# A change to a kernel

A Trainium2 kernel in raw Bass. Each change is traced through the code before it is run; then its result is given, and at the end why.

## The inputs

From the reference program:

~~~python
D_MODEL = 1024
BATCH = 1
SEQ = 256
DEPTH = 4
CHUNK = 64
N_MIXERS = 3
HEAD_DIM = 64
N_HEADS = D_MODEL // HEAD_DIM
D_FF = -(-8 * D_MODEL // (3 * 256)) * 256
RMS_EPS = 1e-6
ROPE_THETA = 10000.0
RW_DECAY_LORA = max(32, int(round(1.8 * D_MODEL ** 0.5 / 32)) * 32)
RW_AAA_LORA = max(32, int(round(1.8 * D_MODEL ** 0.5 / 32)) * 32)
RW_MV_LORA = max(32, int(round(1.3 * D_MODEL ** 0.5 / 32)) * 32)
RW_GATE_LORA = max(32, int(round(0.6 * D_MODEL ** 0.8 / 32)) * 32)
RW_GN_EPS = HEAD_DIM * 1e-5
SB_QBLOCK = 128
DS_TOPK_MAX = 256
DS_IDX_HEADS = 8
DS_IDX_DIM = 64
DS_QBLOCK = CHUNK
DS_IN_WIDTH = 3 * D_MODEL + DS_IDX_HEADS * DS_IDX_DIM + DS_IDX_DIM + DS_IDX_HEADS
N_RWKV = (DEPTH + 2) // 3
N_SB = (DEPTH + 1) // 3
N_DSA = DEPTH // 3
DEPTH_2 = 2
GRID_W = 64
CTX_LEN = 256
EPS = 1e-6
N_MOD = 9
D_FF_2 = 2816
CONV_A_W = 256
CONV_A_K = 3
SGU_W = 256
SGU_GROUPS = 4
SGU_GROUP_W = SGU_W // SGU_GROUPS
CHUNK_2 = 128
DA_HEADS = 4
DA_HEAD_DIM = 64
CONF_W = 256
def setup_inputs(seed=0):
    out = dict(first_inputs(seed))
    for name, value in second_inputs(seed + 1).items():
        if name != "x":
            out[name + "_2"] = value
    return out
def setup_inputs(seed=0):
    import zlib
    import numpy as np
    out = dict(_drawn_inputs(seed))
    spreads = {}
    factors = {'norm_mix': 3.098,
     'norm_ffn': 3.861,
     'rw_w1': 8.0,
     'rw_w2': 8.0,
     'rw_a0': 3.478,
     'rw_v0': 8.0,
     'rw_v1': 3.573,
     'rw_v2': 3.525,
     'rw_k_k': 5.325,
     'rw_k_a': 3.224,
     'rw_ln_w': 7.197,
     'rw_ln_b': 7.513,
     'ds_q_norm': 8.0,
     'ds_k_norm': 8.0,
     'norm_g_2': 4.588,
     'sgu_b_2': 56.1,
     'lam_p_2': 3.077,
     'subln_g_2': 200.0,
     'conf_db_2': 64.0,
     'conf_ln_g_2': 200.0,
     'conf_ln_b_2': 200.0,
     'final_g_2': 23.686}
    for name, (base, spread) in spreads.items():
        noise = np.random.default_rng([zlib.crc32(name.encode()), seed]).standard_normal(out[name].shape)
        drawn = base * np.exp(spread * noise) if base else spread * noise
        out[name] = jnp.asarray(drawn.astype(out[name].dtype))
    for name, factor in factors.items():
        out[name] = (out[name] * factor).astype(out[name].dtype)
    return out
~~~

## The kernel

This version passes the check below. Parts that the changes do not touch are left out, as marked.

~~~python
from contextlib import ExitStack, contextmanager
import numpy as np
import concourse.bass as bass
import concourse.mybir as mybir
F32 = mybir.dt.float32
F32R = mybir.dt.float32r
ACT = mybir.ActivationFunctionType
ALU = mybir.AluOpType
AX_X = mybir.AxisListType.X
P = 128
S = 256
TT = S // P
D = 1024
C = D // P
# ... lines 15 to 20 left out
NCH = S // CHUNK
# ... lines 22 to 30 left out
RING = 4
# ... lines 32 to 57 left out
    def after(self, eng, sem, n=1):
        have = self.at(eng, sem) + n
        self.start(eng, sem, have)
        if (sem, name_of(eng)) in self.turns:
            i, per = self.turns[sem, name_of(eng)]
            assert have > 0
            return i * per + have
        return have if have > 0 else None
# ... lines 66 to 72 left out
        for sem, k in per.items():
# ... lines 74 to 93 left out
    return Projection(name, C, [(w, 0, 0, 1, 0, operand)], by_chunk=True)
def pair(name, w_a, col_a, kc_a, w_b, col_b, kc_b, n_out, operand_a, operand_b):
    return Projection(name, n_out // P, [(w_a, col_a, 0, kc_a, 0, operand_a), (w_b, col_b, 0, kc_b, 1, operand_b)])
def constants():
# ... lines 98 to 131 left out
    for lv in range(6):
        b = 2 ** lv
        parts[f"upper{lv}"] = ((j // b) % 2 == 0) & (i // b == j // b + 1)
        parts[f"lower{lv}"] = ((i // b) % 2 == 0) & (j // b == i // b + 1)
# ... lines 136 to 162 left out
def build(nc, a, out, CONST_AT):
# ... lines 164 to 167 left out
    ADA_GROUPS = N_MOD * D // ADA_N
    ADA_FIRST = ADA_GROUPS - 4 * NCH
    ADA_SETS = 3
    with ExitStack() as ctx:
# ... lines 172 to 178 left out
        def sem(name):
            return ctx.enter_context(nc.semaphore(name))
# ... lines 181 to 206 left out
        W = []
# ... lines 208 to 237 left out
        after, repeat = counts.after, counts.repeat
# ... lines 239 to 260 left out
        ada_landed = [sem(f"ada_landed{i}") for i in range((ADA_SETS - 1) * RING)]
        hi_ready = sem("hi_ready")
        lo_ready = sem("lo_ready")
        panels_done = sem("panels_done")
        bank_free = sem("bank_free")
        operand_ready = sem("operand_ready")
        consts_set = sem("consts_set")
        vec_turned = sem("vec_turned")
        vec_ready = sem("vec_ready")
        x_turned = sem("x_turned")
        x_ready = sem("x_ready")
        squares_ready = sem("squares_ready")
        partial_squares = sem("partial_squares")
        last_square = sem("last_square")
        scaled_taken = sem("scaled_taken")
        gate_ready = sem("gate_ready")
        sums_ready = sem("sums_ready")
        std_ready = sem("std_ready")
        silu_ready = sem("silu_ready")
        hidden_ready = sem("hidden_ready")
        dve_step = sem("dve_step")
        act_step = sem("act_step")
        out_landed = sem("out_landed")
        head_in = sem("head_in")
        head_sums = sem("head_sums")
        head_taken = sem("head_taken")
        root_ready = sem("root_ready")
        lora_in = sem("lora_in")
        lora_mid = sem("lora_mid")
        lora_act = sem("lora_act")
        lora_out = sem("lora_out")
        lora_taken = sem("lora_taken")
        ada_rows = sem("ada_rows")
        ada_turned = sem("ada_turned")
        ada_ready = sem("ada_ready")
        direct_used = sem("direct_used")
        exp_ready = sem("exp_ready")
        decay_ready = sem("decay_ready")
        scan_in = sem("scan_in")
        gram_ready = sem("gram_ready")
        turned_ready = sem("turned_ready")
        turned_taken = sem("turned_taken")
        gram_taken = sem("gram_taken")
        inv_half = sem("inv_half")
        inv_half_taken = sem("inv_half_taken")
        inv_off = sem("inv_off")
        inv_taken = sem("inv_taken")
        rhs_ready = sem("rhs_ready")
        rhs_taken = sem("rhs_taken")
        sol_ready = sem("sol_ready")
        sol_taken = sem("sol_taken")
        chunk_out = sem("chunk_out")
# ... lines 313 to 318 stand in the diff
        exps_ready = sem("exps_ready")
        later_in = sem("later_in")
        later_ready = sem("later_ready")
        logit_ready = sem("logit_ready")
        att_ready = sem("att_ready")
        heads_out = sem("heads_out")
        heads_taken = sem("heads_taken")
        idx_ready = sem("idx_ready")
        idx_act = sem("idx_act")
        ds_squared = sem("ds_squared")
        ds_sums = sem("ds_sums")
        ds_roots = sem("ds_roots")
        idx_taken = sem("idx_taken")
        att_turned = sem("att_turned")
        att_turned_taken = sem("att_turned_taken")
        small_landed = sem("small_landed")
        small_ready = sem("small_ready")
        h_ready = sem("h_ready")
        hi_part = sem("hi_part")
        turn_in = sem("turn_in")
        turned_out = sem("turned_out")
        out_ready = sem("out_ready")
        ctx_landed = sem("ctx_landed")
        cond_ready = sem("cond_ready")
        lam_in = sem("lam_in")
        lam_sums = sem("lam_sums")
        lam_exp = sem("lam_exp")
        sgu_free = sem("sgu_free")
        sgu_landed = sem("sgu_landed")
        sgu_turned = sem("sgu_turned")
        sgu_copied = sem("sgu_copied")
        sgu_out = sem("sgu_out")
        glu_ready = sem("glu_ready")
        conf_ready = sem("conf_ready")
        conf_act = sem("conf_act")
        merged_step = sem("merged_step")
        da_scores = sem("da_scores")
        da_max = sem("da_max")
        da_exp = sem("da_exp")
        da_mix = sem("da_mix")
        da_turned = sem("da_turned")
        da_copied = sem("da_copied")
        da_out = sem("da_out")
        da_stored = sem("da_stored")
        da_sums = sem("da_sums")
        da_squared = sem("da_squared")
        da_banks = sem("da_banks")
        counts.start(nc.sync, lo_ready, -RING)
        counts.start(nc.tensor, bank_free, -RING)
        counts.start(nc.scalar, merged_step, -2)
        AH_v, AL_v = v3(AH, AW), v3(AL)
        A = (AH_v[:, :, 0:S], AL_v)
# ... lines 371 to 447 left out
        def steps_of(eng, g, per, step, peel=False, last_straight=False):
            full = g.steps // g.body
            first = 1 if peel or any(counts.at(eng, x) < 0 for x in per) else 0
            last = full - (1 if last_straight else 0)
            for s in range(first * g.body):
                step(s, s % g.body)
            if last - first > 1:
                with repeat(eng, last - first, per) as i:
                    for j in range(g.body):
                        step((i + first) * g.body + j, j)
                begin = last * g.body
# ... lines 459 to 495 left out
        def sp_panels(sp, name):
# ... lines 497 to 499 left out
            def step(s, j):
                for k in range(g.pps):
                    slot = (g.p0 + j * g.pps + k) % RING
                    if behind_direct and isinstance(s, int) and s * g.pps + k < RING:
                        last = int(order[at - 1].name[3:]) * ADA_GROUPS * RING + RING * (ADA_GROUPS - ADA_SETS)
                        sp.wait_ge(direct_used, last + s * g.pps + k + 1)
# ... lines 506 to 511 left out
        def pool_panels(pool, name):
            g = G[name]
            def step(s, j):
                for k, (_, _, _, nk, _, _) in enumerate(g.panels):
# ... lines 516 to 518 left out
                    pool.tensor_tensor(wlo[slot][:, 0:n], raw[slot][:, 0:n], whi[slot][:, 0:n],
                                                   ALU.subtract).then_inc(lo_ready, 1)
# ... lines 521 to 590 left out
        def dve_prepare(dve, host, s):
# ... lines 592 to 598 left out
            if (host, s) in FILL_AT:
# ... lines 600 to 604 left out
                def low(c):
                    dve.wait_ge(hi_part, after(dve, hi_part))
                    dve.scalar_tensor_tensor(u.lo(c), HALF_H[c % 2], u.shift(c), u.hi(c), ALU.add,
                                             ALU.subtract).then_inc(operand_ready, 1)
# ... lines 609 to 642 left out
        def dve_low_parts(dve, name, until):
            only_squares = FFN[name].gain is None
            for c in range(low_made[0], min(until, C - 1) if only_squares else until):
                dve.wait_ge(hi_part, after(dve, hi_part))
                if not only_squares:
                    dve.tensor_tensor(AL_v[:, c, :], SCALED, AH_v[:, c, 0:S], ALU.subtract).then_inc(operand_ready, 1)
# ... lines 649 to 655 left out
        def dve_shift_columns(dve, name):
# ... lines 657 to 662 left out
            dve.tensor_tensor(AH_v[:, :, S + 1:S + 2], m, AH_v[:, :, S:S + 1], ALU.subtract)
# ... lines 664 to 760 left out
        def take_copy(dve, dst, scale=None):
            def take(s, j, banks):
                o = dst[:, bass.ds(s * S, S)]
                if scale is None:
                    dve.tensor_copy(o, banks[0][:, 0:S]).then_inc(bank_free, 1)
                else:
                    dve.tensor_scalar(o, banks[0][:, 0:S], scale, None, ALU.mult).then_inc(bank_free, 1)
            return take
        def take_tokens(dve, dst):
            def take(s, j, banks):
                for tt in range(TT):
                    dve.tensor_copy(dst[:, tt, bass.ds(s * S, S)], banks[tt][:, 0:S]).then_inc(bank_free, 1)
            return take
        def take_residual(dve, x, gate=None):
            def take(s, j, banks):
                o = x[:, bass.ds(s * S, S)]
                if gate is None:
                    dve.tensor_tensor(o, o, banks[0][:, 0:S], ALU.add).then_inc(bank_free, 1)
                else:
                    dve.scalar_tensor_tensor(o, banks[0][:, 0:S], gate[:, bass.ds(s, 1)], o,
                                                          ALU.mult, ALU.add).then_inc(bank_free, 1)
            return take
        def split(dve, src, dst=None):
# ... lines 784 to 788 left out
            dve.tensor_tensor(lo[:, 0:n], src, hi[:, 0:n], ALU.subtract).then_inc(operand_ready, 1)
# ... lines 790 to 809 left out
        def dve_norm(dve, x, gain, h, shift=None, to_operand=True):
# ... lines 811 to 813 left out
            def rest(c):
# ... lines 815 to 817 left out
                if shift:
                    op = dve.scalar_tensor_tensor(AL[:, o], h[:, o], shift(c), AH_v[:, c, 0:S], ALU.add, ALU.subtract)
                else:
                    op = dve.tensor_tensor(AL[:, o], h[:, o], AH_v[:, c, 0:S], ALU.subtract)
# ... lines 822 to 891 left out
        def dve_ffn_explicit(dve, name):
            hidden = bank[5][:, 0:S]
            def take(s, j, banks):
                dve.wait_ge(silu_ready, after(dve, silu_ready))
                o = bass.ds(s * S, S)
                dve.tensor_tensor(hidden, silu[j % 2][:, :], banks[1][:, 0:S], ALU.mult).then_inc(bank_free, 2)
# ... lines 898 to 900 left out
                dve.tensor_tensor(HL[:, o], hidden, HH[:, o], ALU.subtract).then_inc(hidden_ready, 1)
# ... lines 902 to 904 left out
        def dve_ffn(dve, name):
# ... lines 906 to 917 left out
            def step(s, j):
                banks = [bank[(g.t0 + j * g.tiles + t) % RING] for t in range(g.tiles)]
                b = j % 2
                dve.wait_ge(panels_done, after(dve, panels_done))
                if f.shift is not None:
                    dve.tensor_reduce(offset[:, b:b + 1], banks[0][:, S:S + 2], AX_X, ALU.add)
                dve.tensor_tensor(bank[6][:, b * S:(b + 1) * S], banks[0][:, 0:S], RSTD[:, :], ALU.mult).then_inc(gate_ready, 1)
                dve.wait_ge(panels_done, after(dve, panels_done))
                if f.shift is not None:
                    dve.tensor_reduce(offset[:, 2:3], banks[1][:, S:S + 2], AX_X, ALU.add)
                dve.tensor_tensor(up, banks[1][:, 0:S], RSTD[:, :], ALU.mult).then_inc(bank_free, 2)
                dve.wait_ge(bank_free, after(dve, bank_free, 2))
                dve.wait_ge(silu_ready, after(dve, silu_ready))
                if f.shift is None:
                    op = dve.tensor_tensor(hidden, up, silu[b][:, :], ALU.mult)
                else:
                    op = dve.scalar_tensor_tensor(hidden, up, offset[:, 2:3], silu[b][:, :], ALU.add, ALU.mult)
                op.then_inc(dve_step, 1)
                dve.wait_ge(dve_step, after(dve, dve_step))
                o = bass.ds(s * S, S)
                dve.tensor_copy(HH[:, o], hidden).then_inc(dve_step, 1)
                dve.wait_ge(dve_step, after(dve, dve_step))
                dve.tensor_tensor(HL[:, o], hidden, HH[:, o], ALU.subtract).then_inc(hidden_ready, 1)
                dve.wait_ge(hidden_ready, after(dve, hidden_ready))
            counts.start(dve, bank_free, g.t0)
            steps_of(dve, g, {panels_done: 4, gate_ready: 0, silu_ready: 2, bank_free: 4, dve_step: 4, hidden_ready: 2}, step)
            dve.wait_ge(bank_free, tiles_of(f"{name}.up"))
        def pe_heads(pe, mat, src, chunks=C, first=4, ready=head_in):
            pe.wait_ge(ready, after(pe, ready))
            for c in range(chunks):
                mm = pe.matmul(bank[first + c // 2][:, (c % 2) * S:(c % 2 + 1) * S], mat, src[:, c * S:(c + 1) * S],
                               start=True, stop=True)
                if c % 2 or c == chunks - 1:
                    mm.then_inc(head_sums, 1)
        def dve_heads(dve, take, chunks=C, first=4):
            for c in range(0, chunks, 2):
                dve.wait_ge(head_sums, after(dve, head_sums))
                n = min(2, chunks - c) * S
                op = take(slice(c * S, c * S + n), bank[first + c // 2][:, 0:n])
            return op
        def act_inverse_root(act, t):
            act.activation(t, t, ACT.Ln).then_inc(act_step, 1)
            act.wait_ge(act_step, after(act, act_step))
            act.activation(t, t, ACT.Exp, scale=-0.5).then_inc(root_ready, 1)
        offset = sb("offset", 4)
        log_probe = sb("log_probe", 1)
        LAM = sb("LAM", 8)
        RW_H, RW_D, RW_XA, RW_XB, RW_R, RW_K, RW_A, RW_CUM, RW_G = W[0], W[1], W[2], CTX, W[3], W[4], W[6], W[7], W[8]
        RW_T, KEPT = W[8], LAM
        RW_Q, RW_P, RW_B, RW_Y, RW_BONUS = W[3], W[0], W[1], W[4], W[2]
        lora_wa, lora_g, lora_gv = silu[0], silu[1], hid
        WEND = sb("WEND", C * NCH)
        Q4 = 512
        GPQ = [CTX[:, k * 2 * Q4:(k + 1) * 2 * Q4].rearrange("p (c k t) -> p c k t", k=2, t=DH) for k in range(2)]
        PQ = front[:, :].rearrange("p (w n) -> p w n", w=4)[:, 0:4:3, :]
        BC = sb("BC", 2 * C * S, at=w_at[6])[:, :].rearrange("p (c n s t) -> p c n s t", n=NCH, s=2, t=CHUNK)
        work = [sb(f"scan{k}", Q4, at=l_at + k * Q4 * 4) for k in range(7)]
        IY, IX, IT, LOFF, RHS, TBC1, STATE = (t[:, :] for t in work)
        L_, VS, TBC = W[1][:, 0:Q4], [W[1][:, k * Q4:(k + 1) * Q4] for k in (1, 2)], [W[1][:, 3 * Q4:4 * Q4], TBC1]
        PAST = const("past")
        KK_MIN = 1e-24
        HALF = [slice(h * Q4 // 2, (h + 1) * Q4 // 2) for h in range(2)]
        INV_BANKS = [(bank[0], bank[3], bank[2]), (bank[1], bank[6], bank[4])]
        GRAM_BANKS = [(bank[5], bank[2]), (bank[6], bank[4])]
# ... lines 982 to 988 stand in the diff
        cond = sb("cond", C * 32)
        ada_tok = sb("ada_tok", ADA_N, at=a_at + C * AW * 4)
        both = [sb(f"both{l}", N_MOD * C * 2) for l in range(D2)]
        def rw_values(layer):
            return VF if layer == 0 else W[5]
        def lora_parts(layer):
            parts = [("w", RW_XB, lw1, L_W), ("a", RW_XB, la1, L_A)]
            if layer:
                parts.append(("v", RW_XA, lv1, L_V))
            return parts + [("g", RW_XB, lg1, L_G)]
        def sp_lora(sp, j):
            for t, w, n in ((lw1, "rw_w1", L_W), (la1, "rw_a1", L_A), (lg1, "rw_g1", L_G)):
                sp.dma_start(t[:, :].rearrange("p (c m) -> p c m", m=n),
                                            a[w][j].rearrange("(c p) m -> p c m", p=P)).then_inc(lora_landed, 16)
            sp.dma_start(lwa2[0:64, :], a["rw_w2"][j]).then_inc(lora_landed, 16)
            sp.dma_start(lwa2[64:128, :], a["rw_a2"][j]).then_inc(lora_landed, 16)
            sp.dma_start(lg2[:, :], a["rw_g2"][j][0:P, :]).then_inc(lora_landed, 16)
            sp.dma_start(lgv2[0:32, :], a["rw_g2"][j][P:L_G, :]).then_inc(lora_landed, 16)
            if j:
                sp.dma_start(lv1[:, :].rearrange("p (c m) -> p c m", m=L_V),
                                            a["rw_v1"][j - 1].rearrange("(c p) m -> p c m", p=P)).then_inc(lora_landed, 16)
                sp.dma_start(lgv2[32:64, :], a["rw_v2"][j - 1]).then_inc(lora_landed, 16)
        def pe_lora(pe, part, first=False):
            pe_lora_in(pe, part, first)
            pe_lora_out(pe, part)
        def pe_lora_in(pe, part, first=False):
            name, x, w1, n = part
            pe.wait_ge(lora_in, after(pe, lora_in))
            if not first:
                pe.wait_ge(lora_taken, after(pe, lora_taken, 4))
            base = {"w": 0, "a": 64, "v": 32, "g": 0}[name]
            m = min(n, P)
            w3 = w1[:, :].rearrange("p (c m) -> p c m", m=n)
            for c in range(C):
                mm = pe.matmul(bank[4][base:base + m, 0:S], w3[:, c, 0:m], x[:, c * S:(c + 1) * S],
                               start=c == 0, stop=c == C - 1)
            if n > P:
                for c in range(C):
                    mm = pe.matmul(bank[5][0:n - P, 0:S], w3[:, c, P:n], x[:, c * S:(c + 1) * S],
                                   start=c == 0, stop=c == C - 1)
            mm.then_inc(lora_mid, 1)
        def lora_banks(name):
            return bank[1:4] if name == "g" else bank[4:8]
        def pe_lora_out(pe, part, act_known=False):
            name = part[0]
            banks = lora_banks(name)
            if not act_known:
                pe.wait_ge(lora_act, after(pe, lora_act))
            for t in range(C):
                if t >= len(banks):
                    pe.wait_ge(lora_taken, after(pe, lora_taken))
                o, cols = banks[t % len(banks)][:, 0:S], slice(t * P, (t + 1) * P)
# ... lines 1041 to 1066 left out
        def act_lora_out(act, part, j):
            name = part[0]
            dst = {"w": RW_CUM, "a": RW_A, "v": RW_XA, "g": RW_G}[name]
            banks = lora_banks(name)
            for t in range(C):
                act.wait_ge(lora_out, after(act, lora_out))
                o, i = dst[:, t * S:(t + 1) * S], banks[t % len(banks)][:, 0:S]
# ... lines 1074 to 1126 left out
        def dve_entry(dve, layer):
# ... lines 1128 to 1137 left out
            for i in range(C + 2):
# ... lines 1139 to 1143 left out
                if 1 <= i <= C:
# ... lines 1145 to 1147 left out
                    dve.tensor_tensor(RW_D[:, o + 1:o + S], rw_h(c)[:, 0:S - 1], RW_H[:, o + 1:o + S],
                                      ALU.subtract).then_inc(dve_step, 1)
# ... lines 1150 to 1154 left out
                if i >= 2:
                    c = i - 2
                    dve.wait_ge(hi_part, after(dve, hi_part))
                    dve.tensor_tensor(AL_v[:, c, :], rw_mixed(c), AH_v[:, c, 0:S], ALU.subtract).then_inc(operand_ready, 1)
# ... lines 1159 to 1165 left out
        def act_rwkv(act, layer):
# ... lines 1167 to 1206 left out
            for ch in range(NCH):
# ... lines 1208 to 1214 left out
                for lv in range(1, 6):
                    for h, banks in zip(HALF, INV_BANKS):
                        act.wait_ge(inv_half, after(act, inv_half))
                        o, i = IT[:, h], banks[0][:, h]
                        if lv == 5:
                            o, i = blocks(o, lv, 1), blocks(i, lv, 1)
                        act.activation(o, i, ACT.Copy).then_inc(inv_half_taken, 1)
                    if lv == 2:
                        act.wait_ge(rhs_ready, after(act, rhs_ready))
                        act.activation(RHS, bank[5][:, :], ACT.Copy).then_inc(rhs_taken, 1)
                    if ch == 1 and lv < 5:
                        if lv == 1:
                            act.wait_ge(bonus_gated, after(act, bonus_gated))
                        for c in (2 * lv - 2, 2 * lv - 1):
                            cs = slice(c * S, (c + 1) * S)
                            op = act.activation(RW_G[:, cs], RW_G[:, cs], ACT.Copy, scale=vec("rw_ln_w", layer // 3, c))
                        if lv == 4:
                            op.then_inc(gate_scaled, 1)
                for h, banks in zip(HALF, INV_BANKS):
                    act.wait_ge(sol_ready, after(act, sol_ready))
                    for s, r in enumerate((slice(0, DH), slice(DH, P))):
                        act.activation(VS[s][r, h], banks[0][r, h], ACT.Copy, scale=-1.0).then_inc(sol_taken, 1)
                act_ada_rows(act, ADA_BANK, 4)
                for k, h in enumerate(HALF):
# ... lines 1239 to 1305 left out
        def blocks(t, lv, odd):
            return t.rearrange("p (m two w) -> p m two w", two=2, w=1 << lv)[:, :, odd, :]
        def pe_scan(pe, layer):
# ... lines 1309 to 1316 left out
            def fill():
                ch, v = visits[0] // VISITS, visits[0] % VISITS
                visits[0] += 1
                if v in ADA_VISITS:
                    if ch and v == 0:
                        pe.wait_ge(ada_ready, after(pe, ada_ready))
                    n = ADA_VISITS.index(v)
                    pe_ada_half(pe, ADA_FIRST + RING * ch + n // 2, n % 2, ADA_BANK)
                elif v == VISITS - 1:
                    pe_ada_turn(pe, ADA_BANK, 4)
            pe.wait_ge(scan_in, after(pe, scan_in))
            pe.wait_ge(ada_ready, after(pe, ada_ready))
            for ch in range(NCH):
# ... lines 1330 to 1333 left out
                last = ch == NCH - 1
# ... lines 1335 to 1338 left out
                def crossed(o, stat, mov, c):
                    for r, x in zip(SIDES, SIDES[::-1]):
                        mm = pe.matmul(sq(o, c, x), stat(c, r), mov(c, r), start=True, stop=True)
                    return mm
                def of(t):
                    return lambda c, r: tok(t, c, r)
                def eye(c, r):
                    return const("ident")[r, r]
                def keys(c, r):
                    return BC[r, c, ch].rearrange("p s t -> p (s t)")
                def queries(c, r):
                    return PQ[r, :, c * S + ch * CHUNK:c * S + (ch + 1) * CHUNK]
                def b_of(c, r):
                    return BC[r, c, ch, SIDES.index(r), :]
                for c in range(C):
                    mm = straight(bank[0], of(RW_P), b_of, c)
                    turn = crossed(bank[1], of(V), eye, c)
                for c in range(C // 2, C):
                    mm = crossed(bank[3], of(RW_P), b_of, c)
                mm.then_inc(gram_ready, 1)
                turn.then_inc(turned_ready, 1)
                if ch:
                    pe.wait_ge(y_taken, after(pe, y_taken))
                for h in range(2):
                    if ch:
                        pe.wait_ge(state_ready, after(pe, state_ready))
                    if ch and h:
                        pe.wait_ge(y_taken, after(pe, y_taken))
                    for c, r in halves[h]:
                        mm = pe.matmul(GRAM_BANKS[h][SIDES.index(r)][:, c % 4 * P:(c % 4 + 1) * P], keys(c, r), queries(c, r),
                                       start=True, stop=True)
                    mm.then_inc(gram_ready, 1)
                pe.wait_ge(turned_taken, after(pe, turned_taken))
                pe.wait_ge(gram_taken, after(pe, gram_taken))
                if not last:
                    for c, r in heads:
                        mm = pe.matmul(bank[1 - SIDES.index(r)][:, c * DH:(c + 1) * DH], keys(c, r), eye(c, r), start=True, stop=True)
                    mm.then_inc(turned_ready, 1)
                fill()
                for lv in range(1, 6):
                    fill()
                    pe.wait_ge(inv_taken, after(pe, inv_taken, 2))
                    if lv == 1 and not last:
                        pe.wait_ge(turned_taken, after(pe, turned_taken))
                    for k in range(C // 2):
                        for h, c in enumerate((k, k + C // 2)):
                            for r in SIDES:
                                o, y = sq(INV_BANKS[h][0], c, other(r) if h else r), sq(IY, c, r)
                                if lv == 5:
                                    o, y = blocks(o, lv, 1), blocks(y, lv, 1)
                                mm = pe.matmul(o, sq(LOFF, c, r), y, start=True, stop=True)
                    mm.then_inc(inv_half, 2)
                    fill()
                    fill()
# ... lines 1393 to 1398 stand in the diff
                            mm = pe.matmul(blocks(sq(INV_BANKS[h][1], c, r), lv, 1), sq(IX, c, x), blocks(sq(IT, c, x), lv, 1),
                                           start=True, stop=True)
                        return mm
                    def grow_x(h, c):
                        for r in SIDES:
# ... lines 1404 to 1426 stand in the diff
                        mm.then_inc(side_done, 1)
                    if lv == 2:
                        if ch:
                            pe.wait_ge(side_done, after(pe, side_done))
                        for c, r in heads:
                            x, s = other(r), SIDES.index(r)
                            mm = pe.matmul(sq(bank[5], c, r), GPQ[s][x, c, 0, :], sq(VS[s], c, x), start=not ch and c == 0, stop=c == C - 1)
                        mm.then_inc(rhs_ready, 1)
                pe.wait_ge(rhs_taken, after(pe, rhs_taken))
                for h in range(2):
                    fill()
                    pe.wait_ge(inv_taken, after(pe, inv_taken))
                    for c, r in halves[h]:
                        mm = pe.matmul(sq(INV_BANKS[h][0], c, r), sq(IY, c, r), sq(RHS, c, r), start=True, stop=True)
                    mm.then_inc(sol_ready, 1)
                firsts, lasts = (0, C // 2), (C // 2 - 1, C - 1)
                if ch:
                    for h in range(2):
                        for c, r in halves[h]:
                            mm = pe.matmul(sq(OUT_BANKS[h], c, r), sq(STATE, c, r), tok(RW_Q, c, r), start=c in firsts, stop=False)
                        mm.then_inc(side_done, 1)
                for h in range(2):
                    fill()
                    if ch:
                        pe.wait_ge(side_done, after(pe, side_done))
                    pe.wait_ge(sol_taken, after(pe, sol_taken, 2))
                    for c, r in halves[h]:
                        s = SIDES.index(r)
                        mm = pe.matmul(sq(OUT_BANKS[h], c, r), VS[s][:, c * DH:(c + 1) * DH], GPQ[s][:, c, 1, :],
                                       start=not ch and c in firsts, stop=c in lasts)
                    if not last:
                        for c, r in halves[h]:
                            s = SIDES.index(r)
                            mm = pe.matmul(sq(STATE_BANKS[h], c, r), TBC[s][:, c * DH:(c + 1) * DH], VS[s][:, c * DH:(c + 1) * DH],
                                           start=True, stop=True)
                    mm.then_inc(chunk_out, 1)
                fill()
            assert visits[0] == NCH * VISITS
            pe.wait_ge(ada_ready, after(pe, ada_ready))
        def pe_rwkv(pe, layer):
            parts = lora_parts(layer)
            pe_entry(pe, layer)
            if layer == 0:
                pe_small_tables(pe)
            pe.wait_ge(lora_landed, after(pe, lora_landed, 16 * (9 if layer else 7)))
            pe_lora(pe, parts[0], first=True)
            pe_panels(pe, f"rw{layer}.k")
            pe_lora(pe, parts[1])
            tile = pe_panels(pe, f"rw{layer}.v", by_hand=True)
            if layer:
                pe_lora_in(pe, parts[2])
            tile(0)
# ... lines 1479 to 1499 left out
            pe.wait_ge(centre_made, after(pe, centre_made))
            for p in range(4):
                if p % 2 == 0:
                    pe.wait_ge(head_in, after(pe, head_in))
                for c in range(2):
                    cs = slice((2 * p + c) * S, (2 * p + c + 1) * S)
                    mm = pe.matmul(CENTRED[p][:, c * S:(c + 1) * S], CENTRE[:, :], RW_Y[:, cs], start=True, stop=True)
                mm.then_inc(centred, 1)
            for p in range(4):
                pe.wait_ge(centre_squares, after(pe, centre_squares))
                for c in range(2):
                    cs = slice((2 * p + c) * S, (2 * p + c + 1) * S)
                    mm = pe.matmul(SPREAD[p][:, c * S:(c + 1) * S], const("headones"), RW_B[:, cs], start=True, stop=True)
                mm.then_inc(spread_ready, 1)
            pe.wait_ge(centred_taken, after(pe, centred_taken, 4))
            pe_first_tiles(pe, f"rw{layer}.out", FIRST_TILES)
            tile = pe_panels(pe, f"rw{layer}.out", by_hand=True, chunked=True)
            for s in range(FIRST_TILES, C):
                tile(s)
        def dve_scan(dve, layer):
            def masked(dst, src, mask):
                return dve.tensor_tensor(dst.rearrange("p (c t) -> p c t", t=DH), src.rearrange("p (c t) -> p c t", t=DH),
                                         const(mask).unsqueeze(1).to_broadcast([P, dst.shape[1] // DH, DH]), ALU.mult)
            def eye_minus(t):
                v = t.rearrange("p (c t) -> p c t", t=DH)
                return dve.scalar_tensor_tensor(v, v, -1.0, const("eye64").unsqueeze(1).to_broadcast([P, C, DH]),
                                                ALU.mult, ALU.add)
            wend = WEND[:, :].rearrange("p (c n) -> p c n", n=NCH)
            for ch in range(NCH):
                dve.wait_ge(gram_ready, after(dve, gram_ready))
                masked(L_, bank[0][:, :], "below")
                for h, b in zip(HALF, (bank[0], bank[3])):
                    op = masked(IX[:, h], b[:, h], "lower0")
                op.then_inc(gram_taken, 1)
                dve.wait_ge(gram_taken, after(dve, gram_taken))
                eye_minus(IX)
                for h in range(2):
                    dve.wait_ge(gram_ready, after(dve, gram_ready))
                    for s, r in enumerate((slice(0, DH), slice(DH, P))):
                        g = GRAM_BANKS[h][s][r, :].rearrange("p (c k t) -> p c k t", k=2, t=DH)[:, :, 0, :]
                        y = IY[r, HALF[h]].rearrange("p (c t) -> p c t", t=DH)
                        op = dve.tensor_tensor(y, g, const("upper0")[r, :].unsqueeze(1).to_broadcast([DH, C // 2, DH]), ALU.mult)
                op.then_inc(dve_step, 1)
                dve.wait_ge(dve_step, after(dve, dve_step))
                eye_minus(IY)
                for h in HALF:
                    masked(LOFF[:, h], L_[:, h], "lower1").then_inc(inv_taken, 1)
                for h in range(2):
                    for s in range(2):
                        g = GRAM_BANKS[h][s][:, :].rearrange("p (c t) -> p c t", t=P)
                        o = GPQ[s][:, h * C // 2:(h + 1) * C // 2].rearrange("p c k t -> p c (k t)")
                        dve.tensor_tensor(o, g, PAST.unsqueeze(1).to_broadcast([P, C // 2, P]), ALU.mult).then_inc(gram_taken, 1)
# ... lines 1552 to 1567 stand in the diff
                        for c in (2 * lv - 2, 2 * lv - 1):
                            cs = slice(c * S, (c + 1) * S)
                            op = dve.scalar_tensor_tensor(RW_BONUS[:, cs], RW_BONUS[:, cs], vec("rw_ln_b", layer // 3, c),
                                                          RW_G[:, cs], ALU.add, ALU.mult)
                        if lv == 4:
                            op.then_inc(bonus_gated, 1)
                            dve.wait_ge(bonus_gated, after(dve, bonus_gated))
                    elif ch == 0:
                        dve.scalar_tensor_tensor(CENTRE[:, :], const("headones"), -1.0 / DH, const("ident"),
                                                 ALU.mult, ALU.add).then_inc(centre_made, 1)
                for k, h in enumerate(HALF):
                    dve.wait_ge(chunk_out, after(dve, chunk_out))
                    cs = slice(k * C // 2, (k + 1) * C // 2)
                    if ch == NCH - 1:
                        continue
                    src = STATE_BANKS[k][:, h]
                    if ch:
                        dve.tensor_tensor(STATE[:, h], STATE[:, h], src, ALU.add).then_inc(dve_step, 1)
                        dve.wait_ge(dve_step, after(dve, dve_step))
                        src = STATE[:, h]
                    dve.tensor_tensor(STATE[:, h].rearrange("p (c t) -> p c t", t=DH), src.rearrange("p (c t) -> p c t", t=DH),
                                      wend[:, cs, ch:ch + 1].to_broadcast([P, C // 2, DH]), ALU.mult).then_inc(state_ready, 1)
                    dve.wait_ge(state_ready, after(dve, state_ready))
            dve.wait_ge(head_in, after(dve, head_in, 2))
        def dve_rwkv(dve, layer):
            j = layer // 3
            V = rw_values(layer)
            dve_entry(dve, layer)
            def mixed(k, dst):
                for c in range(C):
                    cs = slice(c * S, (c + 1) * S)
                    op = dve.scalar_tensor_tensor(dst[:, cs], RW_D[:, cs], vec("rw_mix", 6 * j + k, c), RW_H[:, cs],
                                                  ALU.mult, ALU.add)
                return op
            mixed(3, RW_XB).then_inc(lora_in, 1)
            dve.wait_ge(lora_in, after(dve, lora_in))
            mixed(1, RW_XA).then_inc(dve_step, 1)
            dve.wait_ge(dve_step, after(dve, dve_step))
            if layer == 0:
                dve_small_tables(dve)
            dve_take_r(dve, layer)
            split(dve, RW_XA)
            dve.wait_ge(lora_mid, after(dve, lora_mid))
            mixed(4, RW_XB).then_inc(lora_in, 1)
            dve.wait_ge(lora_in, after(dve, lora_in))
            op = mixed(2, RW_XA)
            if layer:
                op.then_inc(lora_in, 1)
                dve.wait_ge(lora_in, after(dve, lora_in))
            else:
                op.then_inc(dve_step, 1)
                dve.wait_ge(dve_step, after(dve, dve_step))
# ... lines 1620 to 1627 left out
            def blended_value(s, j, banks):
                o, first, ps = V[:, s * S:(s + 1) * S], VF[:, s * S:(s + 1) * S], banks[0][:, 0:S]
                dve.tensor_tensor(o, first, ps, ALU.subtract).then_inc(dve_step, 1)
# ... lines 1631 to 1691 left out
            def low(p):
                dve.wait_ge(hi_part, after(dve, hi_part))
                dve.tensor_tensor(OUTL[:, pairs[p]], SPREAD[p][:, :], OUTH[:, pairs[p]], ALU.subtract).then_inc(operand_ready, 2)
# ... lines 1695 to 1809 left out
        def dve_sb(dve, layer):
# ... lines 1811 to 1813 left out
            def masked(hd):
                b = hd % 4
                dve.wait_ge(exps_ready, after(dve, exps_ready))
                ps = bank[SB_BANK[b]][:, 0:SB_N]
                dve.scalar_tensor_tensor(SB_SP[b], ps, 0.0, SB_SP[b], ALU.max, ALU.add).then_inc(dve_step, 1)
                dve.wait_ge(dve_step, after(dve, dve_step))
                dve.tensor_tensor(SB_MASKED[b], SB_SP[b], const("earlier"), ALU.mult).then_inc(later_in, 1)
                dve.tensor_tensor(SB_LOG[hd % 8], ps, SB_SP[b], ALU.subtract).then_inc(dve_step, 1)
                dve.wait_ge(dve_step, after(dve, dve_step))
                dve.wait_ge(later_in, after(dve, later_in))
            def logits(hd):
                dve.wait_ge(later_ready, after(dve, later_ready))
                o = SB_LOG[hd % 8]
                dve.tensor_tensor(o, o, bank[6 + hd % 2][:, 0:SB_N], ALU.subtract).then_inc(logit_ready, 1)
# ... lines 1828 to 1831 left out
            def store(pair_):
# ... lines 1833 to 1837 left out
                dve.tensor_tensor(OUTL[:, cs], bank[c % 2][:, 0:S], OUTH[:, cs], ALU.subtract).then_inc(operand_ready, 1)
# ... lines 1839 to 1842 left out
            for st in range(G["sb.v"].steps):
                tile(st)
                if st == 1:
                    for hd in pairs[0]:
                        masked(hd)
            for g, pair_ in enumerate(pairs):
                for hd in pair_:
                    logits(hd)
                if g + 1 < len(pairs):
                    for hd in pairs[g + 1]:
                        masked(hd)
# ... lines 1854 to 2035 left out
        def dve_ds(dve, layer):
            dve_norm(dve, X, lambda c: vec("norm_mix", layer, c), W[0])
            def take_angles(dst, sine, gain=None, squared=False):
                def take(st, j, banks):
                    ps, cs = banks[0][:, 0:S], slice(st * S, (st + 1) * S)
# ... lines 2041 to 2166 left out
            def store(hd):
# ... lines 2168 to 2172 left out
                dve.tensor_tensor(OUTL[:, cs], bank[c % 2][:, 0:S], OUTH[:, cs], ALU.subtract).then_inc(operand_ready, 1)
# ... lines 2174 to 2323 left out
        def dve_lambda_out(dve, l):
            dve.wait_ge(lam_exp, after(dve, lam_exp))
            dve.tensor_tensor(LAM[:, 4:5], LAM[:, 1:2], LAM[:, 0:1], ALU.subtract).then_inc(dve_step, 1)
# ... lines 2327 to 2561 left out
        def pe_mix(pe, l, s):
# ... lines 2563 to 2603 left out
            score_at, _, turn_at, output_at, last = unit_steps(s)
            for n, b in enumerate(MERGE_ORDER[0:3]):
                tile = pe_panels(pe, f"{pre}.{b}out", by_hand=True)
                for st in range(C):
# ... lines 2608 to 2620 left out
                    if i == last + 1:
# ... lines 2622 to 2631 left out
        def act_mix(act, l, s):
# ... lines 2633 to 2676 left out
            score_at, _, turn_at, output_at, last = unit_steps(s)
            for n, b in enumerate(MERGE_ORDER[0:3]):
                tile = gated(b, by_hand=True)
                for st in range(C):
# ... lines 2681 to 2690 left out
                    if i == last:
                        act.wait_ge(da_stored, after(act, da_stored, NU))
                        act.activation(W[6][:, 0:4 * S], DO, ACT.Square).then_inc(da_squared, 1)
                    if i == last + 1:
# ... lines 2695 to 2708 left out
        def take_angles(dve, dst, sine):
            def take(st, j, banks):
                ps, cs = banks[0][:, 0:S], slice(st * S, (st + 1) * S)
# ... lines 2712 to 2714 left out
        def dve_mix(dve, l, s):
# ... lines 2716 to 2760 left out
            def take_ab(st, j, banks):
                o = AB[:, st * S:(st + 1) * S]
                if st in (4, 5):
                    dve.wait_ge(bank_free, ab.t0 + st - 1)
                    dve.tensor_tensor(o, banks[0][:, 0:S], cg[:, (st - 4) * S:(st - 3) * S], ALU.mult).then_inc(bank_free, 1)
                else:
                    dve.tensor_copy(o, banks[0][:, 0:S]).then_inc(bank_free, 1)
# ... lines 2768 to 2779 left out
            def conv_a():
# ... lines 2781 to 2784 left out
                for i, o, w in zip(ins, outs, taps):
# ... lines 2786 to 2788 left out
                for i, o, w in zip(ins, outs, taps):
# ... lines 2790 to 2792 left out
                for i, o, w in zip(ins, outs, taps):
# ... lines 2794 to 2804 left out
            def gated_unit():
                dve.wait_ge(sgu_out, after(dve, sgu_out))
                hi, lo = branch_parts("b")
                for k in range(2):
# ... lines 2809 to 2817 left out
                    op = dve.tensor_tensor(lo[:, k, :], ps, hi[:, k, :], ALU.subtract)
# ... lines 2819 to 2850 left out
            def merged(b, by_hand=False):
                def take(st, j, banks):
                    dve.wait_ge(silu_ready, after(dve, silu_ready))
                    o = MERGED[:, st * S:(st + 1) * S] if isinstance(st, int) else MERGED[:, bass.ds(st * S, S)]
                    v = banks[0][:, 0:S]
# ... lines 2856 to 2868 left out
            def take_last(st, j, banks):
# ... lines 2870 to 2872 left out
                dve.scalar_tensor_tensor(gated, silu[j % 2][:, :], 1.0, banks[0][:, 0:S], ALU.add, ALU.mult).then_inc(bank_free, 2)
# ... lines 2874 to 2878 left out
                dve.scalar_tensor_tensor(OUTL[:, cs], total, 0.5, OUTH[:, cs], ALU.mult, ALU.subtract).then_inc(operand_ready, 1)
                dve.wait_ge(operand_ready, after(dve, operand_ready))
            maxima, mix, store = dve_diff(dve, s)
            score_at, mix_at, _, output_at, last = unit_steps(s)
            out_hi, out_lo = branch_parts("c")
            for n, b in enumerate(MERGE_ORDER[0:3]):
                tile = merged(b, by_hand=True)
                for st in range(C):
# ... lines 2887 to 2906 left out
                    if i == last + 2:
                        for k in range(2):
# ... lines 2909 to 2916 left out
                            op = dve.tensor_tensor(out_lo[:, cs], p3, out_hi[:, cs], ALU.subtract)
# ... lines 2918 to 3068 left out
~~~

## The check

Each version is built for the chip and then run in the instruction-level simulator with its race detector on. The run must end, and the outputs must be finite and agree with the reference within bounds. A version can fail by a data race, a semaphore race, a deadlock, NaN or inf, wrong values, a read of memory that it has not written, or a refusal by the build. The simulator fills memory that was never written with NaN and refuses most reads of bytes that still belong to an earlier tile.

## Change 1, to the kernel above

~~~diff
--- before.py
+++ after.py
@@ -313,6 +313,7 @@
         state_ready = sem("state_ready")
         y_taken = sem("y_taken")
         side_done = sem("side_done")
+        x_taken = sem("x_taken")
         z_ready = sem("z_ready")
         ds_z_ready = sem("ds_z_ready")
         att_raw = sem("att_raw")
@@ -982,7 +983,7 @@
         OUT_BANKS, STATE_BANKS = (bank[5], bank[4]), (bank[2], bank[6])
         ADA_BANK = bank[7]
         VISITS = 1 + 5 * 4 + 4 + 1
-        ADA_VISITS = (0, 4, 8, 12, 15, 18, 20, 23)
+        ADA_VISITS = (0, 3, 7, 11, 15, 19, 21, 23)
         CENTRE = sb("CENTRE", P, at=a_at)
         CENTRED, SPREAD = bank[0:4], bank[4:8]
         FIRST_TILES = 3
@@ -1393,6 +1394,8 @@
                     if lv == 1:
                         pe.wait_ge(gram_taken, after(pe, gram_taken, 4))
                     pe.wait_ge(inv_half_taken, after(pe, inv_half_taken, 2))
+                    if lv > 1:
+                        pe.wait_ge(x_taken, after(pe, x_taken))
                     def grow_y(h, c):
                         for r in SIDES:
                             x = other(r) if h else r
@@ -1404,23 +1407,15 @@
                             mm = pe.matmul(blocks(sq(INV_BANKS[h][2], c, r), lv, 0), sq(IT, c, r), blocks(sq(IX, c, r), lv, 0),
                                            start=True, stop=True)
                         return mm
+                    for k in range(C // 2):
+                        grow_y(0, k)
+                        mm = grow_y(1, k + C // 2)
+                    mm.then_inc(inv_off, 1)
+                    fill()
                     if lv < 5:
-                        for k in range(C // 2):
-                            grow_y(1, k + C // 2)
-                            mm = grow_x(0, k)
-                        for k in range(C // 2):
-                            mm = grow_y(0, k)
+                        for c in range(C):
+                            mm = grow_x(c // (C // 2), c)
                         mm.then_inc(inv_off, 1)
-                        fill()
-                        for k in range(C // 2):
-                            mm = grow_x(1, k + C // 2)
-                        mm.then_inc(inv_off, 1)
-                    else:
-                        for k in range(C // 2):
-                            grow_y(0, k)
-                            mm = grow_y(1, k + C // 2)
-                        mm.then_inc(inv_off, 2)
-                        fill()
                     if lv == 1 and ch:
                         for c, r in heads:
                             mm = pe.matmul(sq(bank[5], c, r), tok(RW_P, c, r), sq(STATE, c, r), start=c == 0, stop=False)
@@ -1552,16 +1547,22 @@
                 dve.wait_ge(inv_taken, after(dve, inv_taken, 2))
                 dve.wait_ge(gram_taken, after(dve, gram_taken, 4))
                 for lv in range(1, 6):
+                    dve.wait_ge(inv_half, after(dve, inv_half, 2))
+                    if lv < 5:
+                        masked(LOFF, L_, f"lower{lv + 1}")
+                    dve.wait_ge(inv_off, after(dve, inv_off))
                     for h, banks in zip(HALF, INV_BANKS):
+                        y, dy = blocks(IY[:, h], lv, 1), blocks(banks[1][:, h], lv, 1)
+                        op = dve.tensor_tensor(y, y, dy, ALU.subtract)
+                    op.then_inc(inv_taken, 2)
+                    if lv < 5:
                         dve.wait_ge(inv_off, after(dve, inv_off))
-                        y, dy = blocks(IY[:, h], lv, 1), blocks(banks[1][:, h], lv, 1)
-                        last = dve.tensor_tensor(y, y, dy, ALU.subtract)
-                        if lv < 5:
+                        for h, banks in zip(HALF, INV_BANKS):
                             x, dx = blocks(IX[:, h], lv, 0), blocks(banks[2][:, h], lv, 0)
-                            dve.tensor_tensor(x, x, dx, ALU.subtract)
-                            last = masked(LOFF[:, h], L_[:, h], f"lower{lv + 1}")
-                        last.then_inc(inv_taken, 1)
-                        dve.wait_ge(inv_taken, after(dve, inv_taken))
+                            op = dve.tensor_tensor(x, x, dx, ALU.subtract)
+                        op.then_inc(x_taken, 1)
+                        dve.wait_ge(x_taken, after(dve, x_taken))
+                    dve.wait_ge(inv_taken, after(dve, inv_taken, 2))
                     if ch == 0 and lv < 5:
                         if lv == 1:
                             dve.wait_ge(lora_taken, after(dve, lora_taken, 8))
~~~

### Trace

1. The hunks, in order.
   - Semaphore `x_taken` is added.
   - `ADA_VISITS` changes from (0,4,8,12,15,18,20,23) to (0,3,7,11,15,19,21,23). It steers fills into `bank[7]`.
   - `pe_scan`: for `lv > 1`, PE waits on `x_taken` after `inv_half_taken`.
   - `pe_scan`: all `grow_y` (banks 3 and 6) now run first and raise `inv_off` by 1. One `fill()` follows, then for `lv < 5` all `grow_x` (banks 2 and 4) with another `inv_off` of 1.
   - `dve_scan`: it waits on `inv_half`, rewrites all of `LOFF`, updates both halves of `IY` (`inv_taken` +2), then both halves of `IX` (`x_taken` +1), and waits on its own increments.

2. Fill count. One fill precedes the loop. Each level has one at the start, two after `inv_half` and one after `grow_y`, so 5·4 = 20. The solve loop adds two, the output loop two, and the end one: 26 = `VISITS`, and `visits[0] == NCH * VISITS` holds. The new tuple has eight entries, so `n // 2` still runs 0,0,1,1,2,2,3,3. None equals 25, so the `pe_ada_turn` branch remains reachable. The first is still 0, keeping the `ada_ready` wait for later chunks. The last is still 23, which precedes the `sol_taken` wait, so ACT's `act_ada_rows` after its solution copies has its producer in the same place. The body of `pe_ada_half` is left out; the order of its calls in `fill()` is unchanged and only bank 7 is passed to it there.

3. Counts of `inv_off`. Per chunk PE gives two on each of levels 1 to 4 and one on level 5, 9 in all. DVE waits for one before `IY`, and for one more before `IX` when `lv < 5`: also 9. In chunk 0 the DVE thresholds run 1,2 at level 1, 3,4 at level 2, and 9 at level 5. PE's increments reach these values at the matching matmuls. The old `else` branch gave 2 at level 5, and both its increment and its second DVE wait are gone.

4. Counts of `inv_taken`. The two initial masks give 2, and five levels give 2 each: 12 per chunk. PE waits for 2 at each of five levels and for 1 at each of two solve halves: 12. DVE's own waits are 2 before the loop and 2 per level: 12. The jump by two from 10 to 12 satisfies both solve waits, 11 and 12. Both `IY` halves are complete at that moment, because the increment rides on the second of two in-order DVE instructions.

5. Counts of `x_taken` and `inv_half`. DVE raises `x_taken` at levels 1 to 4, and PE waits at levels 2 to 5: four each per chunk, aligned over chunks and over the second rwkv layer. PE raises `inv_half` by 2 per level. ACT consumes it as two waits of one; DVE now waits for 2 per level. Both follow 10 per chunk, and a second waiter takes nothing from the first.

6. Can the early `LOFF` write overtake PE's read of it? The reader is `pe.matmul(o, sq(LOFF, c, r), y, ...)`, whose last matmul carries `mm.then_inc(inv_half, 2)`. The Trainium skill (TensorE: Matmul & The Clock Gate) states that matmuls start and end in program order, so the last completion covers all eight pairs. DVE writes after that. The next `LOFF` read waits on `inv_taken`, raised by a later DVE instruction. `grow_y` and `grow_x` read only `IX` and `IT`. The mask runs from `lower2` to `lower5`, all built by `range(6)`. `masked` over 512 columns broadcasts to 8 blocks, as the earlier `masked(L_, ...)` did.

7. Does the `IY` update disturb `grow_x`, now in flight beside it? DVE reads banks 3 and 6 and writes `IY`. PE writes banks 2 and 4 and reads `IT` and `IX`. The fill between them falls on visits 4, 8, 12 and 16, none of them in `ADA_VISITS`, so it issues nothing. No bank is shared and no SBUF bytes are shared, so this overlap is clean.

8. Does PE's next level run into the `IX` update? After `inv_taken`, level 2 may begin while DVE still reads banks 2 and 4 and writes `IX`. PE then reads `LOFF` and `IY` and writes banks 0 and 1; ACT reads those and writes `IT`. The side products at levels 1 and 2 write bank 5. Nothing touches banks 2 and 4 or `IX` until `grow_y`, which comes after `pe.wait_ge(x_taken, ...)`. The DVE `IX` write itself follows the second `inv_off`, hence all `grow_x` reads. ACT's overwrite of `IT` waits for the next `inv_half`, a later matmul than `grow_x`. Each of the three orderings has its own semaphore.

9. Bank reuse after the loop. `STATE_BANKS` are 2 and 6, `OUT_BANKS` 5 and 4. The last DVE read of banks 2 and 4 is level 4's `IX` update, waited for by PE at level 5 through `x_taken`. The last read of banks 3 and 6 is level 5's `IY` update, covered by the solve's `inv_taken`; both precede the state matmuls and the next chunk's gram matmuls. At level 1 the gram reads of banks 2, 4, 5 and 6 are held off by the kept `gram_taken` wait.

10. DVE against itself. The Trainium skill (VectorE: DVE Perf Modes) warns that a same-engine read after write needs a semaphore. The next `IY` update comes after `wait_ge(inv_taken, ..., 2)`, and the next `IX` update after `wait_ge(x_taken, ...)`. Before level 1, `eye_minus(IY)` and the first `LOFF` are covered by the wait for two on `inv_taken`; `eye_minus(IX)` by the `dve_step` wait after the later `IY` masks. Each instruction has one PSUM operand, in fp32, which the engine allows.

11. Row tiles. Could the merged order bring two row tiles into one bank and quadrant? For h = 0, `grow_y` keeps `x = r` in bank 3; for h = 1 it uses `other(r)` in bank 6. `grow_x` uses `IT` and `IX` on `r` for banks 2 and 4. Each output quadrant keeps one row tile, whichever order the halves take.

12. Deadlock. PE's level 2 half needs `inv_taken` of level 1, which needs only the first `inv_off`. PE's `x_taken` wait needs the second `inv_off`, issued one level earlier. DVE's `inv_half` wait follows the `inv_taken` that PE needs to produce it. In chunk 0, DVE's `lora_taken` wait still sits after the level's increments. There is no cycle.

13. Values. `grow_y` and `grow_x` both see the pre-update `IX` and the current `IT`, as before; the sums are the same. The riskiest new access is the `IX` update overlapping PE's next level; `pe.wait_ge(x_taken, after(pe, x_taken))` closes it. One more semaphore is a small growth, though the full total is not printed. The forecast is a pass.

Verdict before the run: it passes the check (chance of passing: 92 in 100).

### Result

The version passed the check. It also gave the right result on a Trainium2 chip.

## Why change 1 passed

A near version failed with a data race:

~~~text
RaceCondition: Single-core race (core 0)
WRITE(scan3_114) without proper synchronization with prior op READ(scan3_114) which is PE instruction #1178, but this WRITE is only synchronized with PE instructions through #1157.
Prior Instruction I-11971 :  PE Matmult wait:S[turned_taken]>=4 out=[dt.float32@bank0_set:[[512, 64], [1, 64]]] in=[dt.float32@scan0_111_set:[[512, 64], [1, 64]], dt.float32@scan3_114_set:[[512, 64], [1, 64]]] start_tensor_calc=True stop_tensor_calc=True tile_size=(64, 64) tile_position=(0, 0) 
[cut]
~~~

From that version to this one:

~~~diff
--- before.py
+++ after.py
@@ -1548,6 +1548,6 @@
                 dve.wait_ge(gram_taken, after(dve, gram_taken, 4))
                 for lv in range(1, 6):
+                    dve.wait_ge(inv_half, after(dve, inv_half, 2))
                     if lv < 5:
-                        dve.wait_ge(inv_half, after(dve, inv_half, 2))
                         masked(LOFF, L_, f"lower{lv + 1}")
                     dve.wait_ge(inv_off, after(dve, inv_off))
~~~

The place most easily broken is the early rewrite `masked(LOFF, L_, f"lower{lv + 1}")`, issued while PE may still read `LOFF`. It is held off by `dve.wait_ge(inv_half, after(dve, inv_half, 2))`, which stands outside `if lv < 5`, so it runs on all five levels.

PE raises `inv_half` by 2 on each of five levels, 10 per chunk. With the wait on every level DVE also counts 10. The near version had it inside `if lv < 5`: 8 per chunk. In its second chunk, level 1 then asked for 10, a value reached in the first chunk's level 5, where 12 was needed. The wait passed early.

The message fits: the prior READ of `scan3_114` (`LOFF`, the fourth of `work`) is a matmul into bank 0 with full 64-wide blocks, waiting `turned_taken` at 4. That is likely the first level-1 product of the second chunk. The racing WRITE was ordered only after PE instruction #1157, not #1178. The part of the message shown here does not print the racing instruction, but in the printed code `LOFF` is written on DVE.

The deciding rule, that a wait's running target must count every increment up to the one that covers the access, where nothing else orders that access, comes from the code's `after`; the message confirms it.

The trace in hindsight. The forecast was right. Step 6, resting on step 5's count of 10 per chunk for PE and DVE, decided it: the wait for all of a level's `inv_half` precedes the `LOFF` rewrite. The near version shows what a count of 8 does. The other recounts agree: 26 fills, 9 `inv_off`, 12 `inv_taken`, 4 `x_taken` per chunk.

Step 10's "one PSUM operand" fits the `IY` and `IX` updates; the `LOFF` rewrite and `eye_minus` read no PSUM, which is allowed as well.

Step 2 rested partly on `pe_ada_half`, left out, and step 13 on a semaphore total not printed; the pass settles both for the check. The result also settles the overlap doubts of steps 7 to 9, and the chip run gave the right values.

To carry over. When a wait on a running count is moved under a condition in a loop, recount its total per outer trip against the increments: a skipped wait leaves every later target low. Here the skipped wait was the last of the trip, so the first stale pass came in the next outer trip.
